# A change to a kernel

A Trainium2 kernel in raw Bass. Each change is traced through the code before it is run; then its result is given, and at the end why.

## The inputs

From the reference program:

~~~python
D_MODEL = 1024
BATCH = 1
SEQ = 256
DEPTH = 2
CHUNK = 64
HEAD_DIM = 64
ROT_DIM = HEAD_DIM // 4
ROPE_THETA = 500000.0
N_HEADS_A = 6
N_HEADS_B = 5
N_HEADS_C = 5
WIDTH_A = N_HEADS_A * HEAD_DIM
WIDTH_B = N_HEADS_B * HEAD_DIM
WIDTH_C = N_HEADS_C * HEAD_DIM
MIX_WIDTH = WIDTH_A + WIDTH_B + WIDTH_C
IDX_HEADS = 8
IDX_DIM = 64
TOPK_MAX = 256
PREV_CHUNKS = 8
BAND = (PREV_CHUNKS + 1) * CHUNK
REL_CLIP = 128
Q_BLOCK = 128
N_BRANCH = 3
FFN_HIDDEN = -(-8 * D_MODEL // (3 * 256)) * 256
RMS_EPS = 1e-6
FORGET_BIAS_LO = 2.0
FORGET_BIAS_HI = 6.0
SPLIT_SIZES = (WIDTH_A, WIDTH_A, WIDTH_A, IDX_HEADS * IDX_DIM, IDX_DIM, IDX_HEADS,
               3 * WIDTH_B, 3 * WIDTH_C, N_HEADS_C, N_BRANCH * D_MODEL)
IN_WIDTH = sum(SPLIT_SIZES)
N_MIXERS = 2
MOBA_HEADS = 16
MOBA_BLOCK = 256
MOBA_TOPK = 3
MOBA_Q_CHUNK = 32
DIL_GROUPS = ((128, 1), (512, 4), (2048, 16))
DIL_HEADS_PER_GROUP = 4
DIL_HEADS = DIL_HEADS_PER_GROUP * len(DIL_GROUPS)
DIL_BLOCK = 128
def setup_inputs(seed=0):
    out = dict(first_inputs(seed))
    for name, value in second_inputs(seed + 1).items():
        if name != "x":
            out[name + "_2"] = value
    return out
def setup_inputs(seed=0):
    import zlib
    import numpy as np
    out = dict(_drawn_inputs(seed))
    spreads = {}
    factors = {'ada_b': 3.32, 'norm1_g': 3.155}
    for name, (base, spread) in spreads.items():
        noise = np.random.default_rng([zlib.crc32(name.encode()), seed]).standard_normal(out[name].shape)
        drawn = base * np.exp(spread * noise) if base else spread * noise
        out[name] = __import__('jax').numpy.asarray(drawn.astype(out[name].dtype))
    for name, factor in factors.items():
        out[name] = (out[name] * factor).astype(out[name].dtype)
    return out
~~~

## The kernel

This version passes the check below. Parts that the changes do not touch are left out, as marked.

~~~python
from contextlib import ExitStack
import numpy as np
import concourse.bass as bass
from concourse import mybir
F32 = mybir.dt.float32
F32R = mybir.dt.float32r
I32 = mybir.dt.int32
ALU = mybir.AluOpType
ACT = mybir.ActivationFunctionType
AX_X = mybir.AxisListType.X
P = 128
S = 256
# ... lines 13 to 27 left out
RMS_EPS, LN_EPS = 1e-6, 1e-5
# ... lines 29 to 49 left out
def proj_pieces(j):
    out = []
    for a, b, d in zip(PROJ_SRC, PROJ_SRC[1:], PROJ_DST):
# ... lines 53 to 58 left out
        else:
            out.append([lo - j * PW, d, hi - lo])
# ... lines 61 to 73 left out
POOLED_AT = (1, 5, 10, 14, 19, 23, 28, 32)
BRANCHES = ((0, "C"), (1, "C"), (0, "B"), (0, "A"), (1, "B"), (1, "A"))
BRANCH_K = {"A": (0, (0, 1, 2)), "B": (3, (0, 1, 2)), "C": (5, (3, 4, 5))}
def constants():
# ... lines 78 to 80 left out
    parts = [("ident", np.eye(P)), ("eps", np.tile(np.array([[RMS_EPS, LN_EPS]]), (P, 1)))]
    rot = DH // 4
    inv = np.float32(500000.0) ** (-np.arange(0, rot, 2, dtype=np.float32) / np.float32(rot))
    parts.append(("inv", np.tile(inv.astype(np.float32)[None], (P, 1))))
    parts += [("causal", np.where(d >= 0, 0.0, NEG))]
    parts += [("band", np.where(k // CHUNK <= (P + p) // CHUNK, 0.0, NEG))]
    parts.append(("tri", np.where(P + p <= np.arange(3 * P)[None, :], 1 / SCALE, 0.0)))
    inv2 = (1.0 / (np.float32(10000.0) ** (np.arange(0, DH, 2, dtype=np.float32) / np.float32(DH)))).astype(np.float32)
    for t in range(NT):
        ang = ((t * P + p).astype(np.float32) * inv2[None]).astype(np.float32).astype(np.float64)
        parts.append((f"cc{t}", np.concatenate([np.cos(ang), np.cos(ang)], 1)))
        parts.append((f"ss{t}", np.concatenate([-np.sin(ang), np.sin(ang)], 1)))
    for g, (window, dil) in enumerate(DIL):
        parts.append((f"dil{g}", np.where((d >= 0) & (d <= window) & (d % dil == 0), 0.0, NEG)))
    at, cols = {}, 0
    for name, a in parts:
        at[name] = (cols, cols + a.shape[1])
        cols += a.shape[1]
    return np.concatenate([a for _, a in parts], 1).astype(np.float32), at
class Signal:
    def __init__(self, sem, name, book):
        self.sem, self.name, self.known, self.new = sem, name, book[0], book[1]
# ... lines 103 to 107 left out
    def at(self, event):
        return self.known[self.name, event] if self.known else 1
def plan():
    chunks, stream = [], []
    count = {"w": 0, "ada": 0, "vec": 0}
    pair = [0]
    def dilated_out(key, cc):
        c = dict(key=key, kind="gemm", pair=pair[0] % 2, ncols=CW, units=[])
        pair[0] += 1
        for k0, step, order in DIL_TILES:
# ... lines 118 to 120 left out
            c["units"].append(u)
        chunks.append(c)
        return c
    def chunk(key, src, row0, ktiles, col0, ncols, steps=None):
        c = dict(key=key, kind="gemm", pair=pair[0] % 2, ncols=ncols, units=[])
        pair[0] += 1
        for k0 in range(0, ktiles, UNIT_K):
# ... lines 128 to 131 left out
            c["units"].append(u)
        chunks.append(c)
        return c
    def tile_chunk(key, tiles):
        c = dict(key=key, kind="gemm", pair=pair[0] % 2, ncols=CW, units=[])
        pair[0] += 1
        for name, l, n in tiles:
            c["units"].append(dict(kind="w", index=count["w"], n=UNIT_K, ncols=CW, src=("tiles", name, l, n)))
            count["w"] += 1
        chunks.append(c)
# ... lines 142 to 146 left out
    def ada(l, c):
        units = []
        for i in range(KT // UNIT_K):
            units.append(dict(kind="ada", index=count["ada"], l=l, c=c, i=i))
            count["ada"] += 1
        return dict(key=("ada", l, c), kind="ada", units=units, bank=FIRST_BANK.get((l, c), c % 2))
    def norm1_g(l, half):
        return vec(("norm1_g", l, half), ("norm1_g", l), half * CW)
    def ada_vecs(l, c):
        vs = [vec(("ada_b", l, c), ("ada_b", l), c * CW)]
        if c in (2, 3):
            vs.append(norm1_g(l, c - 2))
        if c in (8, 9):
            vs.append(vec(("norm2_g", l, c - 8), ("norm2_g", l), (c - 8) * CW))
        return vs
    def put(c, vec_args=None):
        stream.extend(c["units"][:-1])
        if vec_args:
            stream.append(vec(*vec_args))
        stream.append(c["units"][-1])
    def phase(parts, adas, summed=True, lead=0, tail=0, carried=()):
        units = [(l, c, n) for l, c in adas for n in range(KT // UNIT_K)]
        made = {}
        total = sum(2 if args[0][0] == "fft" else -(-args[3] // UNIT_K) for _, args in parts) - lead - tail
        seen = sent = 0
        for vec_args, args in parts:
            done = []
            c = tile_chunk(*args) if args[0][0] == "fft" else chunk(*args)
            for n, u in enumerate(c["units"]):
                if vec_args and n == len(c["units"]) - 1:
                    stream.append(vec(*vec_args))
                stream.append(u)
                seen += 1
                while sent * total < (seen - lead) * len(units) and sent < len(units):
                    l, a, i = units[sent]
                    if i == 0:
                        made[l, a] = ada(l, a)
                    last_ = i == KT // UNIT_K - 1
                    if last_ and summed:
                        stream.extend(ada_vecs(l, a))
                    stream.append(made[l, a]["units"][i])
                    if last_:
                        done.append(made[l, a])
                    sent += 1
            if vec_args == parts[0][0] and args == parts[0][1]:
                chunks.extend(carried)
            if summed:
                chunks.extend(done)
        return list(made.values())
    scale0, shift0, scale1, shift1 = first = [ada(0, c) for c in (2, 0, 3, 1)]
    chunks.extend(first)
    stream.extend(scale0["units"] + shift0["units"])
    for l in range(DEPTH):
        parts = []
        for j in range(N_PROJ):
            n = min(PW, PROJ_W - j * PW)
            parts.append(((("b_in", l, j), ("b_in", l), j * PW, n), (("proj", l, j), ("w_in", l), 0, KT, j * PW, n)))
        if l == 0:
            (vec0, args0), (vec1, args1) = parts[:2]
            c0, c1 = chunk(*args0), chunk(*args1)
            stream.extend(c0["units"][0:2] + scale1["units"][0:2] + c1["units"][0:1] + scale1["units"][2:4] + shift1["units"][0:1])
            stream.extend(c1["units"][1:2] + shift1["units"][1:4])
            for c, v in ((c0, vec0), (c1, vec1)):
# ... lines 210 to 216 stand in the diff
        for cc, b in BRANCHES:
            k0, at = BRANCH_K[b]
            parts.append((None, (("branch", l, cc, b), ("w_branch", l), k0 * P, 3, cc * CW, CW,
                                 [[[(at[0], 0)], [(at[1], 1)]], [[(at[2], 0)]]])))
        late = phase(parts, [(l, 8), (l, 9)] if l == 0 else [], summed=False, tail=4)
        for cc in range(D // CW):
            put(chunk(("wout", l, cc), ("w_out", l), 0, KT, cc * CW, CW))
            if cc == 0:
                for a in late:
                    stream.extend(ada_vecs(*a["key"][1:]))
                chunks.extend(late)
        parts = []
        parts.append((None, (("ffg", l, 0), ("w_ffn_in", l), 0, KT, 0, CW)))
        parts.append((None, (("ffu", l, 0), ("w_ffn_in", l), 0, KT, FFN, CW)))
        for n in range(CW // P, FFN // P):
            parts.append((None, (("fft", l, n), [("w_ffn_tiles", l, n), ("w_ffn_tiles", l, FFN // P + n)])))
        if l + 1 < DEPTH:
            parts.append((None, (("ffo", l, 0), ("w_ffn_out", l), 0, FFN // P, 0, CW)))
            phase(parts, [(l, 10), (l, 11)] + [(l + 1, c) for c in range(5)], lead=SPLIT, tail=9)
        else:
            phase(parts, [(l, 10), (l, 11)], lead=SPLIT, tail=8)
        if l + 1 < DEPTH:
            rest = chunk(("ffo", l, 1), ("w_ffn_out", l), 0, FFN // P, CW, CW)
            gate1 = ada(l + 1, 5)
            for n, u in enumerate(rest["units"]):
                stream.append(u)
                if n % 2 and n // 2 < len(gate1["units"]):
                    if n // 2 == len(gate1["units"]) - 1:
                        stream.extend(ada_vecs(l + 1, 5))
                    stream.append(gate1["units"][n // 2])
            continue
        for cc in range(D // CW):
            put(chunk(("ffo", l, cc), ("w_ffn_out", l), 0, FFN // P, cc * CW, CW))
    stream.extend(vec(("final_g", h), ("final_g",), h * CW) for h in range(2))
    for i in range(2):
        heads = (MOBA_H, DIL_H)[i]
        w = 3 * heads * DH
        for j in range(-(-w // CW)):
            n = min(CW, w - j * CW)
            put(chunk(("qkv", i, j), (("moba_w_qkv", "dil_w_qkv")[i],), 0, KT, j * CW, n))
        for cc in range(2):
            put(dilated_out(("wo", i, cc), cc) if i else chunk(("wo", i, cc), ("moba_w_o",), 0, heads * DH // P, cc * CW, CW))
# ... lines 259 to 267 left out
    for kind in ("ada", "w"):
# ... lines 269 to 271 left out
    for c in chunks:
        place = c["pair"] if c["kind"] == "gemm" else ("ada", c["bank"])
# ... lines 274 to 289 left out
def program(nc, ctx, dram, out, cat, book):
# ... lines 291 to 298 left out
    ada_ring = [i for i in ring if i["kind"] == "ada"]
# ... lines 300 to 312 left out
    def place(name, shape, dt=F32, at=None):
# ... lines 314 to 317 left out
        top.append(offset + size)
# ... lines 319 to 348 left out
        t, at = place(name, shape, at=free_at[0])
# ... lines 350 to 458 left out
    product = signal("product")
    drained = signal("drained")
# ... lines 461 to 493 left out
        return (l, c) not in FIRST_BANK and ADA_HOME[l][c] != "mod"
    def ada_done_by(u):
        if (u["l"], u["c"], u["i"]) in PE_UNITS:
            return ada_multiplied
        return ada_pooled if u["home"] == "mod" else ada_used
    def vec_ready(e, name):
        v = vec_of[name]
        e.wait_ge(vec_in[v["index"] % NV], 16 * (v["index"] // NV + 1))
        return VEC[:, v["index"] % NV, 0:v["ncols"]]
    vectors = [i for i in stream if i["kind"] == "vec"]
    last_unit = {c["key"]: c["units"][-1]["index"] for c in chunks if c["kind"] == "gemm"}
    def freed_by(vec):
        what, *ix = vec["name"]
        if what in ("norm1_g", "norm2_g"):
            return drained, ("ada", ix[0], ix[1] + (2 if what == "norm1_g" else 8))
        if what in ("ada_b", "b_in", "b_gate"):
            return drained, ({"ada_b": "ada", "b_in": "proj", "b_gate": "gate"}[what], *ix)
        return vec_used, vec["name"]
    pooled = [i for i in ada_ring if i["home"] == "mod"]
    low_order = [(u["l"], u["c"]) for u in ada_ring if u["i"] == 0 and in_two(u["l"], u["c"])]
    low_slot = {chunk_: n % 2 for n, chunk_ in enumerate(low_order)}
    block = ctx.enter_context(nc.Block())
    @block.sync
    def _(sp):
        sp.dma_start(COND, dram["c"].rearrange("b (p k) -> (b p) k", p=P)).then_inc(c_in, 16)
        sp.dma_start(CON[:, 0:n_early], dram["constants"][:, 0:n_early]).then_inc(const_in, 16)
        for item in stream:
            if item["kind"] == "vec":
                n = item["index"]
                if n >= NV:
                    signal_, event = freed_by(vectors[n - NV])
                    sp.wait_ge(signal_.sem, signal_.at(event))
                (name, *ix), col0, ncols = item["src"]
                a = dram[name]
                row = (a[ix[0]:ix[0] + 1, :] if ix else a.rearrange("(a n) -> a n", a=1))[:, col0:col0 + ncols]
                sp.dma_start(VEC[:, n % NV, 0:ncols], row.to_broadcast([P, ncols])).then_inc(vec_in[n % NV], 16)
                continue
            old = item["evicts"]
            if item["kind"] == "ada" and item["home"] == "mod" and item["turn"]:
                continue
            if old is not None and old["kind"] == "w":
                sp.wait_ge(lo_ready.sem, lo_ready.at((old["index"], old["n"] - 1)))
            elif old is not None:
# ... lines 537 to 543 stand in the diff
                if (l, c, i) == (0, 4, 0):
                    sp.dma_start(CON[:, n_early:n_const], dram["constants"][:, n_early:n_const]).then_inc(late_const_in, 16)
                if (l, c, i) == (0, 0, 1):
                    for t in range(NT):
                        sp.dma_start(X[:, t, :], dram["x"][0, t * P:(t + 1) * P, :]).then_inc(x_in[t], 16)
                src = dram["ada_w"][l].rearrange("(p k) n -> p k n", p=P)[:, i * UNIT_K:(i + 1) * UNIT_K, c * CW:(c + 1) * CW]
                sp.dma_start(ada_raw(item), src).then_inc(ada_in[item["home"]][item["slot"]], 16)
            else:
                if item["src"][0] == "tiles":
                    _, name, l, tile = item["src"]
                    n, ncols = UNIT_K, CW
                    a = dram[name][l, tile].rearrange("p (k n) -> p k n", k=UNIT_K)
                else:
                    src, row0, n, col0, ncols = item["src"]
                    step = item["step"] if "step" in item else 1
                    a = tile_rows(src)[row0:row0 + ((n - 1) * step + 1) * P, col0:col0 + ncols].rearrange("(k p) n -> p k n", p=P)[:, ::step, :]
                key = item["index"]
                if key == dil_at:
                    sp.wait_ge(masked.sem, masked.at((DEPTH - 1, HI + HB + HC - 1)))
                    a0, b0 = cat["dil0"][0], cat["dil2"][1]
                    sp.dma_start(DILM[:, :, :], dram["constants"][:, a0:b0].rearrange("p (g k) -> p g k", g=3)).then_inc(dil_in, 16)
                sp.dma_start(RAW[:, item["slot"], 0:n, 0:ncols], a).then_inc(raw_in[item["slot"]], 16)
        for t in range(NT):
            if t == 0:
                sp.wait_ge(rows.sem, rows.at(("h", ("end2", 1), 0, 1)))
                sp.dma_start(out[0, 0:P, :], X[:, 0, :]).then_inc(out_in, 16)
                continue
            for half in range(2):
                sp.wait_ge(vec_used.sem, vec_used.at(("ln_mlp_b", 1, half)))
                if half:
                    sp.wait_ge(pool_made.sem, pool_made.at("last rows"))
                sp.dma_start(out[0, P:S, half * CW:(half + 1) * CW], X[:, 1, half * CW:(half + 1) * CW]).then_inc(out_in, 16)
        sp.wait_ge(out_in, 16 * (NT + 1))
    @block.gpsimd
    def _(pool):
        first_gate = by_key["gate", 0, 0]["units"][0]["index"]
        sums_left = list(pooled)
        def modulation_sum(u):
            pool.wait_ge(act_side.sem, act_side.at(("scaled", u["index"])))
            total = MOD[:, u["c"] * CW:(u["c"] + 1) * CW]
            for k in range(UNIT_K):
                kt = u["i"] * UNIT_K + k
                if kt == 0:
# ... lines 587 to 602 left out
        for u in (i for i in ring if i["kind"] == "w"):
# ... lines 604 to 616 left out
            if u["index"] - first_gate in POOLED_AT:
                modulation_sum(sums_left.pop(0))
# ... lines 619 to 625 left out
    def _(pe):
        todo = [c for c in chunks]
        def values_drained(i):
            if i == 0:
                pe.wait_ge(act_side.sem, act_side.at("values"))
            else:
                pe.wait_ge(drained.sem, drained.at(("qkv", i, first_values(i) + 1)))
        def pair_free(c):
# ... lines 634 to 648 left out
            else:
                pe.wait_ge(drained.sem, drained.at(c["before"]))
        def unit(c, i, A, tiles=range(NT), only=None, amid=None):
            u = c["units"][i]
            if i == 0 and tiles[0] == 0 and not only and c["before"] is not None:
# ... lines 654 to 673 left out
            elif i == len(c["units"]) - 1:
                ins.then_inc(product.sem, product.mark(("first tile", c["key"])))
        def tile_free(c, i):
# ... lines 677 to 679 left out
            elif what == "fft" and l == 0:
# ... lines 681 to 684 left out
            elif what == "fft" and i == 0:
                pe.wait_ge(rows.sem, rows.at(("gate tile", l, n)))
            elif what == "fft":
                pe.wait_ge(drained.sem, drained.at(c["before"]))
            elif i == 0:
# ... lines 690 to 707 left out
        def turned_product(key, between=None):
            c = todo.pop(0)
# ... lines 710 to 714 left out
        def ending(A, following=None):
            c = todo.pop(0)
# ... lines 717 to 736 left out
        def beginning(tag, src, ready, A):
            c = todo.pop(0)
# ... lines 739 to 760 left out
        def gemms(A, n=None, until=None):
            while todo and (todo[0]["key"][0] in until or todo[0]["kind"] == "ada"):
                c = todo.pop(0)
                if c["kind"] == "ada":
# ... lines 765 to 779 left out
        def sums():
            while todo and todo[0]["kind"] == "ada":
                ada_sum(todo.pop(0))
        def turn_and_start(tag, src, ready, A, ntiles=KT, turned_before=0, between=None):
            n_groups = -(-ntiles // 2)
            c = todo.pop(0)
            for n in range(n_groups + 1):
                if between and n == 2:
                    ada_sum(between)
                if turned_before <= n < n_groups:
                    turn(tag, src, range(n_groups), n, ready, ntiles)
                if n:
                    pe.wait_ge(turned_lo.sem, turned_lo.at((tag, n - 1)))
                    unit(c, n - 1, A)
        def wide(tag, following):
            c = todo.pop(0)
            for i in range(len(c["units"])):
                pe.wait_ge(turned_lo.sem, turned_lo.at((tag, 0, 1) if i < CW // P // 2 else (tag, "tile", 2 * i + 1)))
                unit(c, i, AT)
            sums()
            ending(AT, following)
        def attention(tag, heads, src, weave, pipe):
            real = lambda h: 0 <= h < len(heads) and heads[h]["kind"] != "I"
            def weigh_pair(h):
                if real(h) and h % 2:
                    bank = BANK[pipe["tp"][h - 1]]
                    pe.wait_ge(p_turned.sem, p_turned.at((tag, h)))
                    values = [heads[h - 1 + n]["v"] for n in range(2)]
                    turned_probs = [pipe["pt"][:, (h - 1 + n) % pipe["n_pt"], :] for n in range(2)]
                    for n in range(2):
                        pe.matmul(bank[n * DH:(n + 1) * DH, 0:S], src[:, 0, values[n]:values[n] + DH], turned_probs[n][:, 0:S], start=True, stop=False)
                    for n in range(2):
                        ins = pe.matmul(bank[n * DH:(n + 1) * DH, P:S], src[:, 1, values[n]:values[n] + DH], turned_probs[n][:, S:S + P], start=False, stop=True)
                    ins.then_inc(headed.sem, headed.mark((tag, h)))
            def turn_head(h):
                if real(h):
                    pe.wait_ge(evened.sem, evened.at((tag, h)))
                    if h % 2 and pipe["tp"][h - 1] == pipe["tp"][h]:
                        pe.wait_ge(p_turned.sem, p_turned.at((tag, h - 1)))
                    elif real(h - 2) and pipe["tp"][h - 2] == pipe["tp"][h]:
                        pe.wait_ge(turned_lo.sem, turned_lo.at((("o", tag), (h - HI) // 2 - 1)))
                    bank = BANK[pipe["tp"][h]]
                    for at, cols in ((0, slice(S, S + P)), (P, slice(0, P)), (2 * P, slice(P, S))):
                        ins = pe.transpose(bank[:, at:at + P], SM[:, h % N_SM, cols], con("ident"))
                    ins.then_inc(p_in_psum.sem, p_in_psum.mark((tag, h)))
            for k in range(len(heads) + pipe["weigh"]):
                h = k - pipe["score"]
                if 0 <= h < len(heads) and h % 2 == 0:
                    pe.wait_ge(qk_turned.sem, qk_turned.at((tag, h // 2)))
# ... lines 829 to 835 stand in the diff
                        rows_ = slice(n * DH, (n + 1) * DH)
                        pe.matmul(score_bank(h + n)[:, 0:S], pipe["qk"][rows_, slot, P:S], kk[rows_, :], start=True, stop=True)
                    for n in range(2):
                        rows_ = slice(n * DH, (n + 1) * DH)
                        pe.matmul(score_bank(h + n)[:, S:S + P], pipe["qk"][rows_, slot, 0:P], kk[rows_, 0:P], start=True, stop=True)\
                            .then_inc(scored.sem, scored.mark((tag, h + n)))
                if k < len(heads) and k % 2 == 0:
                    one, two = heads[k], heads[k + 1]
                    assert one["kind"] == "I" or two["k"] - one["k"] == two["q"] - one["q"] == DH
                    if k >= 2:
                        pe.wait_ge(qk_turned.sem, qk_turned.at((tag, k // 2 - 1)))
                    with_k = one["kind"] != "I" or one["h"] == 0
                    if one["kind"] == "I" and one["h"] == 0:
                        pe.wait_ge(act_side.sem, act_side.at(("keys", tag)))
                    for what, at in (("q", 0), ("k", S))[:2 if with_k else 1]:
                        for t in range(NT):
                            cols = KEY2[:, t, :] if one[what] == two[what] else src[:, t, one[what]:one[what] + 2 * DH]
                            ins = pe.transpose(BANK[TQ][:, at + t * P:at + (t + 1) * P], cols, con("ident"))
                    ins.then_inc(qk_in_psum.sem, qk_in_psum.mark((tag, k // 2)))
                turn_head(k - pipe["turn"])
                weave(k, lambda: weigh_pair(k - pipe["weigh"]))
        def last_attention(i):
            tag, out, heads = ("two", i), ("o2", i), heads_two(i)
            n_pairs = len(heads) // 2
            for _ in range(first_values(i) - 2):
                c = todo.pop(0)
                for n in range(len(c["units"])):
                    unit(c, n, HT)
            keys, *values = (todo.pop(0) for _ in range(3))
            product_ = todo.pop(0)
            assert product_["key"] == ("wo", i, 0)
            def turn_pair(p):
                one, two = heads[2 * p:2 * p + 2]
                assert two["k"] - one["k"] == two["q"] - one["q"] == DH
                pe.wait_ge(drained.sem, drained.at(("qkv", i, (one["k"] + 2 * DH - 1) // CW)))
                if p:
                    pe.wait_ge(qk_turned.sem, qk_turned.at((tag, p - 1)))
                for what, at in (("q", 0), ("k", S)):
                    for t in range(NT):
                        ins = pe.transpose(BANK[TQ][:, at + t * P:at + (t + 1) * P], QKV[:, t, one[what]:one[what] + 2 * DH], con("ident"))
                ins.then_inc(qk_in_psum.sem, qk_in_psum.mark((tag, p)))
            def score_pair(p):
# ... lines 878 to 890 left out
            def turn_probs(p):
# ... lines 892 to 897 left out
                if (i, p) == (0, 2):
                    pe.wait_ge(drained.sem, drained.at(("qkv", i, first_values(i))))
                elif p >= 2:
# ... lines 901 to 938 left out
            lead = (0, 2)[i]
            value_units(0, lead)
            for p in range(1, n_pairs):
                turn_pair(p)
                value_units(lead + p - 1, lead + p)
# ... lines 944 to 993 left out
        scale0, shift0, scale1, shift1 = (todo.pop(0) for _ in range(4))
# ... lines 995 to 1031 left out
        for l in range(DEPTH):
            n1_rows = lambda t, half: (rows, ("h", ("n1", 1), t, half))
            n2_rows = lambda t, half, l=l: (rows, ("h", ("n2", l), t, half))
            if l == 0:
                tag = ("n1", l)
                c0, c1 = todo.pop(0), todo.pop(0)
# ... lines 1038 to 1092 left out
            while todo[0]["key"][0] in ("gate", "branch"):
                todo.pop(0)
# ... lines 1095 to 1098 left out
            ready = lambda g: (drained, ("branch", l, g // 2, "A"))
# ... lines 1100 to 1108 left out
            c = todo.pop(0)
# ... lines 1110 to 1113 left out
            first_turn = lambda l=l: turn_ffn(pe, turned, turned_lo, rows, drained, ("a", l), 0, CW // P, BANK, TQ, TP, O, con)
            for n in range(CW // P, FFN // P):
                turned_product(("fft", l, n), first_turn if n == CW // P else None)
                sums()
            wide(("a", l), (("n1", 1), O, n1_rows) if l + 1 < DEPTH else (("x", 0), X, x_rows(0)))
        for i in range(2):
            beginning(("x", i), X, x_rows(i), HT)
            last_attention(i)
            m_rows = lambda t, half, i=i: (vec_used, ("ln_mix_b", i, half)) if t else (rows, ("h", ("mid", i), 0, half))
            ending(HT, (("m", i), X, m_rows))
            beginning(("m", i), X, m_rows, HT)
            first_turn = lambda i=i: turn_ffn(pe, turned, turned_lo, rows, drained, ("a2", i), 0, CW // P, BANK, TQ, TP, O, con)
            for n in range(CW // P, DFF // P, 2):
                turned_product(("mit", i, n))
                if n == CW // P:
                    first_turn()
            wide(("a2", i), (("x", 1), X, x_rows(1)) if i == 0 else None)
        assert not todo
    def product_ready(e, key):
        c = by_key[key]
        if c["kind"] == "ada":
            e.wait_ge(product.sem, product.at(key))
            return [BANK[SB_[c["bank"]]]]
        e.wait_ge(unit_used.sem, unit_used.at(last_unit[key]))
        return [BANK[2 * c["pair"] + t] for t in range(NT)]
    def tile_product(e, key, i):
        c = by_key[key]
        e.wait_ge(unit_used.sem, unit_used.at(c["units"][i]["index"]))
        return BANK[2 * c["pair"] + i]
    def pair_parts(p):
        if p == 2:
            return (BT[2], 0, DH), (BT[3], DH, P)
        return (((BT[0], BT[1], None, BT[4], BT[5], HT[:, 0], HT[:, 1], HT[:, 2])[p], 0, P),)
    def pair_banks(key):
        return [BANK[2 * by_key[key]["pair"] + t] for t in range(NT)]
    def tile_ready(e, key, t):
        if t == 0:
            e.wait_ge(product.sem, product.at(("first tile", key)))
        else:
            e.wait_ge(unit_used.sem, unit_used.at(last_unit[key]))
        return BANK[2 * by_key[key]["pair"] + t]
    @block.scalar
    def _(act):
# ... lines 1157 to 1162 stand in the diff
            for k in range(UNIT_K):
                kt = u["i"] * UNIT_K + k
                part = ada_raw(u)[:, k, :]
                ins = act.activation(part if kt else total, part, ACT.Copy, scale=COND[:, kt:kt + 1])
            ins.then_inc(act_side.sem, act_side.mark(("scaled", u["index"])))
        def load_pooled(u):
            act.wait_ge(ada_pooled.sem, ada_pooled.at(u["evicts"]["index"]))
            src = dram["ada_w"][u["l"]].rearrange("(p k) n -> p k n", p=P)[:, u["i"] * UNIT_K:(u["i"] + 1) * UNIT_K, u["c"] * CW:(u["c"] + 1) * CW]
            act.dma_start(ada_raw(u), src).then_inc(ada_in["mod"][0], 16)
        def prep(upto):
            while done[0] < min(upto, len(w_units)):
                u = w_units[done[0]]
                s, n, w = u["index"] % NH, u["n"], u["ncols"]
                raw_ready(act, u)
                if u["index"] >= NH:
                    act.wait_ge(unit_used.sem, unit_used.at(u["index"] - NH))
                act.activation(HI_[:, s, 0:n, 0:w], RAW[:, u["slot"], 0:n, 0:w], ACT.Copy)\
# ... lines 1180 to 1186 stand in the diff
        def bring_exp_table():
            act.activation(NMR[:, 0:1], con("eps")[:, 0:1], ACT.Exp)
        def prep_chunk(key, ahead=NH):
            prep(last_unit[key] + 1 + ahead)
        def turn_hi(tag, A, ntiles=KT, order=None, part=slice(None)):
            for m, g in list(enumerate(order or range(-(-ntiles // 2))))[part]:
                n = min(2, ntiles - 2 * g)
                act.wait_ge(turned.sem, turned.at((tag, g)))
                act.activation(A[:, 2 * g:2 * g + n, 0, :], BANK[(TQ, TP)[m % 2]][:, 0:n * S].rearrange("p (k s) -> p k s", k=n),
                               ACT.Copy).then_inc(turned_hi.sem, turned_hi.mark((tag, g)))
        def first_hi(half):
            act.wait_ge(rows.sem, rows.at(("columns", half)))
            g = 2 * half + 1
            act.wait_ge(turned.sem, turned.at((("n1", 0), g)))
            for k in (2 * g, 2 * g + 1):
                part = BANK[TP][:, k % 2 * S:(k % 2 + 1) * S]
                ins = act.activation(part, part, ACT.Identity, scale=GAINED[:, k:k + 1], bias=SHIFT[:, k:k + 1])
            ins.then_inc(act_side.sem, act_side.mark(("whole", half)))
            for g, (signal_, event) in ((2 * half, (rows, ("whole", half))), (2 * half + 1, (act_side, ("whole", half)))):
                act.wait_ge(signal_.sem, signal_.at(event))
                act.activation(HT[:, 2 * g:2 * g + 2, 0, :], BANK[(TQ, TP)[g % 2]][:, :].rearrange("p (k s) -> p k s", k=2), ACT.Copy)\
                    .then_inc(turned_hi.sem, turned_hi.mark((("n1", 0), g)))
        def unit_rows(half):
            act.wait_ge(rows.sem, rows.at("inverse root"))
            cols = slice(half * CW, (half + 1) * CW)
            for t in range(NT):
                ins = act.activation(O[:, t, cols], X[:, t, cols], ACT.Copy, scale=RR[:, t:t + 1])
            ins.then_inc(act_side.sem, act_side.mark(("unit rows", half)))
        def turn_hi_ffn(tag, j, n):
            for t in range(NT):
                act.wait_ge(turned.sem, turned.at((tag, j, t)))
                act.activation(AT[:, 4 * j:4 * j + n, 0, t * P:(t + 1) * P], BANK[(TQ, TP)[t]][:, 0:n * P].rearrange("p (k s) -> p k s", k=n),
                               ACT.Copy).then_inc(turned_hi.sem, turned_hi.mark((tag, j, t)))
        def hidden_hi(tag, n, h):
            act.wait_ge(rows.sem, rows.at((tag, "hidden", n)))
            act.activation(AT[:, n, 0, :], h, ACT.Copy).then_inc(turned_hi.sem, turned_hi.mark((tag, "hidden", n)))
        def turn_hi_tile(tag, A, n):
            t, half = n // 2, n % 2
            act.wait_ge(turned.sem, turned.at((tag, "tile", n)))
            act.activation(A[:, 4 * half:4 * half + 4, 0, t * P:(t + 1) * P],
                           BANK[(TQ, TP)[n % 2]][:, :].rearrange("p (k s) -> p k s", k=4), ACT.Copy)\
                .then_inc(turned_hi.sem, turned_hi.mark((tag, "tile", n)))
# ... lines 1229 to 1232 left out
                act.wait_ge(act_side.sem, act_side.at(("squares", tag, 0)))
            for t in tiles:
                ins = act.activation(SQ[:, t, :], banks[t][:, :] if banks else X[:, t, half * CW:(half + 1) * CW], ACT.Square,
                                     accum_out=STAT[:, 2 * half + t:2 * half + t + 1])
            ins.then_inc(act_side.sem, act_side.mark(("squares", tag, half) if len(tiles) == NT else ("squares", tag, half, *tiles)))
        def keep_rows(tag, half, banks):
            for t in range(NT):
                ins = act.activation(X[:, t, half * CW:(half + 1) * CW], banks[t][:, :], ACT.Copy)
            ins.then_inc(act_side.sem, act_side.mark(("kept", tag, half)))
        def bring_root_table(tag):
            act.activation(NMR[:, 0:1], con("eps")[:, 0:1], ACT.Sqrt).then_inc(act_chain.sem, act_chain.mark(("table", tag)))
        def root(tag, dst, src, eps, scale):
            act.wait_ge(rows.sem, rows.at(("var", tag)))
            act.activation(dst, src, ACT.Sqrt, scale=scale, bias=con("eps")[:, eps:eps + 1])\
                .then_inc(act_side.sem, act_side.mark(("root", tag)))
        def across_norm(key, tag, rms, next_tag):
            m = min(SPLIT, len(by_key[key]["units"]))
            upto = last_unit[key] + 1 + NH - m
            prep(upto)
            if rms:
                act.wait_ge(act_side.sem, act_side.at(("squares", tag, 0)))
                for t in range(NT):
                    ins = act.activation(STAT[:, 4 + t:5 + t], STAT[:, t:t + 1], ACT.Identity, scale=1.0 / D, bias=con("eps")[:, 0:1])
                ins.then_inc(act_side.sem, act_side.mark(("half mean", tag)))
            bring_root_table(tag)
            for t in range(NT):
                if rms:
                    squares(tag, 1, (rows, ("x", key, t)), (t,), pair_banks(key) if tag == "final" else None)
                    act.wait_ge(act_side.sem, act_side.at(("half mean", tag)))
                    act.wait_ge(act_side.sem, act_side.at(("squares", tag, 1, t)))
                    act.activation(RSTD[:, t:t + 1], STAT[:, 2 + t:3 + t], ACT.Sqrt, scale=1.0 / D, bias=STAT[:, 4 + t:5 + t])\
                        .then_inc(act_side.sem, act_side.mark(("root", (tag, t))))
                else:
                    root((tag, t), RSTD[:, t:t + 1], MV[:, 2 * t + 1:2 * t + 2], 1, 1.0)
                for half in range(2):
                    prep(upto + min(m, 2 * t + half + 1))
                    if next_tag is not None:
                        turn_hi_tile(next_tag, HT, 2 * t + half)
        def pair_hi(l, h):
            p = (h - HI) // 2
            act.wait_ge(headed.sem, headed.at((l, h)))
            for part, lo, hi in pair_parts(p):
# ... lines 1275 to 1280 stand in the diff
            ins.then_inc(evened.sem, evened.mark((tag, h)))
        def attention(tag, heads, weave, pipe):
            for k in range(len(heads) + pipe["turn"]):
                weave(k)
                if k < len(heads) and k % 2 == 0:
                    hd, p = heads[k], k // 2
                    bank = BANK[TQ]
                    slot = pipe["qk"][:, p % pipe["n_qk"], :]
                    act.wait_ge(qk_in_psum.sem, qk_in_psum.at((tag, p)))
                    if p >= pipe["n_qk"]:
                        act.wait_ge(scored.sem, scored.at((tag, 2 * (p - pipe["n_qk"]) + 1)))
                    if hd["kind"] == "I":
                        if hd["h"] == 0:
                            act.activation(KIT[:, :], bank[:, S:2 * S], ACT.Copy)\
                                .then_inc(act_chain.sem, act_chain.mark(("kit", tag)))
                        act.activation(slot[:, 0:S], bank[:, 0:S], ACT.Copy)\
                            .then_inc(qk_turned.sem, qk_turned.mark((tag, p)))
                    else:
                        act.activation(slot, bank[:, :], ACT.Copy)\
                            .then_inc(qk_turned.sem, qk_turned.mark((tag, p)))
                if HI <= k - pipe["score"] - 1 < len(heads):
                    even_probs(tag, k - pipe["score"] - 1)
                h = k - pipe["score"]
                if 0 <= h < len(heads) and heads[h]["kind"] == "I":
                    act.wait_ge(scored.sem, scored.at((tag, h)))
                    score = score_bank(h)[:, 0:3 * P]
                    act.activation(score, score, ACT.Relu).then_inc(exped.sem, exped.mark((tag, h)))
                elif 0 <= h < len(heads):
                    act.wait_ge(masked.sem, masked.at((tag, h)))
                    m = 2 * h
                    act.activation(SM[:, h % N_SM, S:S + P], SM[:, h % N_SM, S:S + P], ACT.Exp, bias=NM[:, m:m + 1], scale=-1.0,
                                   accum_out=RS[:, m:m + 1])
                    act.activation(SM[:, h % N_SM, 0:S], SM[:, h % N_SM, 0:S], ACT.Exp, bias=NM[:, m + 1:m + 2], scale=-1.0,
                                   accum_out=RS[:, m + 1:m + 2]).then_inc(exped.sem, exped.mark((tag, h)))
                h = k - pipe["turn"]
                if h >= HI and h % 2:
                    pair_hi(tag, h)
        def last_attention(i):
            tag, heads = ("two", i), heads_two(i)
            units = lambda n: prep(value_unit(i, n) + 1)
            def qk_copy(p):
                act.wait_ge(qk_in_psum.sem, qk_in_psum.at((tag, p)))
# ... lines 1323 to 1446 left out
        for l in range(DEPTH):
# ... lines 1448 to 1457 left out
            for j in range(N_PROJ):
# ... lines 1459 to 1470 left out
                if (l, j) == (1, 0):
                    act.wait_ge(ada_used.sem, ada_used.at(by_key["ada", 1, 5]["units"][-1]["index"]))
                    bias_rows(1)
            first = by_key[("gate", l, 0)]["units"][0]["index"]
            def gate_tanh(j, l=l):
                act.wait_ge(drained.sem, drained.at(("gate", l, j)))
# ... lines 1477 to 1504 left out
            squares(("n2", l), 0, (drained, ("wout", l, 0)), banks=pair_banks(("wout", l, 0)))
# ... lines 1506 to 1526 left out
            squares(following, 0, (drained, ("ffo", l, 0)), banks=pair_banks(("ffo", l, 0)))
# ... lines 1528 to 1554 left out
    def _(dve):
# ... lines 1556 to 1570 left out
        ada_units = [(n, i) for n, i in enumerate(ring) if i["kind"] == "ada" and ada_done_by(i) is ada_used]
        ada_done = [0]
        ada_pending = []
        ada_order = [c["key"] for c in chunks if c["kind"] == "ada"]
        ada_drained = []
        in_two_done = []
        def may_begin(l, c):
            bank = by_key["ada", l, c]["bank"]
            earlier = [key for key in ada_order[:ada_order.index(("ada", l, c))] if by_key[key]["bank"] == bank]
            return not earlier or earlier[-1] in ada_drained
        def ada_upto(n):
            while ada_done[0] < len(ada_units) and ada_units[ada_done[0]][0] < n:
# ... lines 1583 to 1591 left out
                partial = BANK[SB_[by_key["ada", u["l"], u["c"]]["bank"]]][:, :]
# ... lines 1593 to 1606 left out
                if u["i"] == KT // UNIT_K - 1 and in_two(u["l"], u["c"]):
# ... lines 1608 to 1611 left out
                    in_two_done.append(("ada", u["l"], u["c"]))
                    ins = v.tensor_tensor(SUM_LO[:, low_slot[u["l"], u["c"]], :], partial, SUM_HI[:, cols].bitcast(F32), ALU.subtract)
                tell(ins, ada_used, u["index"])
        def ada_drain(key):
# ... lines 1616 to 1619 left out
            ada_drained.append(key)
            name = {2: "norm1_g", 3: "norm1_g", 8: "norm2_g", 9: "norm2_g"}.get(c)
            if name is None:
                tell(v.tensor_tensor(MOD[:, cols], bank[:, :], b, ALU.add), drained, key)
# ... lines 1624 to 1626 left out
            tell(v.scalar_tensor_tensor(MOD[:, cols], bank[:, :], 1.0, g, ALU.add, ALU.mult), drained, key)
# ... lines 1628 to 1634 left out
        def after(key):
            i = order.index(key) + 1
            while i < len(order) and order[i][0] == "ada":
# ... lines 1638 to 1695 left out
        def across_rms(key, gain, factor, tag, coef, shift, next_tag):
# ... lines 1697 to 1703 left out
            def norm(t):
                first, second = pair_banks((*key[:2], 0))[t], pair_banks(key)[t]
                if coef is not None:
                    ins = v.tensor_tensor(second[:, :], X[:, t, CW:2 * CW], MOD[:, coef + CW:coef + 2 * CW], ALU.mult)
                    if t:
                        tell(ins, drained, key)
# ... lines 1710 to 1806 left out
        for l in range(DEPTH):
            if l == 0:
# ... lines 1809 to 1813 left out
                ada_drained.extend(("ada", 0, c) for c in (2, 0, 3, 1))
# ... lines 1815 to 1835 left out
            for j in range(N_PROJ):
# ... lines 1837 to 1844 left out
                tell(ins, drained, key)
# ... lines 1846 to 1888 left out
            def weave(k, l=l):
# ... lines 1890 to 1896 left out
                elif 4 <= k < 4 + HC:
# ... lines 1898 to 1904 left out
            def late(k, pair_out, l=l):
# ... lines 1906 to 1909 left out
                if u > 0 and u % 4 == 0:
# ... lines 1911 to 1915 left out
                    tell(v.tensor_tensor(GATES[:, 1, j * CW:(j + 1) * CW], banks[1][:, :], b, ALU.add), drained, key)
# ... lines 1917 to 1928 left out
            def branch_out(cc, b, l=l):
# ... lines 1930 to 1938 left out
                if b == "C":
                    tell(ins, drained, key)
# ... lines 1941 to 1944 left out
                tell(ins, drained, key)
# ... lines 1946 to 1953 left out
            def add_to_x(key, gain, factor, tag, coef):
# ... lines 1955 to 1962 left out
                tell(ins, drained, key)
# ... lines 1964 to 1977 left out
            tell(ins, drained, kg)
# ... lines 1979 to 1983 left out
            tell(ins, drained, ku)
            after(ku)
            for n in range(CW // P, FFN // P):
# ... lines 1987 to 1999 left out
                if l:
                    tell(both_parts(u, tile_product(dve, key, 1)), drained, key)
# ... lines 2002 to 2014 left out
        def residual(key):
# ... lines 2016 to 2021 left out
            tell(ins, drained, key)
# ... lines 2023 to 2056 left out
        def last_attention(i):
            tag, heads = ("two", i), heads_two(i)
            nh = len(heads)
            def project(j):
# ... lines 2061 to 2079 left out
                tell(ins, drained, key)
# ... lines 2081 to 2198 left out
def turn_ffn(pe, turned, turned_lo, rows, drained, tag, j, n, BANK, TQ, TP, O, con):
    signal_, event = (drained, ("ffu", tag[1], j)) if tag[0] == "a" else (rows, (*tag, j))
# ... lines 2201 to 2241 left out
~~~

## The check

Each version is built for the chip and then run in the instruction-level simulator with its race detector on. The run must end, and the outputs must be finite and agree with the reference within bounds. A version can fail by a data race, a semaphore race, a deadlock, NaN or inf, wrong values, a read of memory that it has not written, or a refusal by the build. The simulator fills memory that was never written with NaN and refuses most reads of bytes that still belong to an earlier tile. The race detector takes semaphore waits and drains, with what follows from them, as order. Queue order serves between TensorE's matmuls and transposes, except in the row-tile case below; on another engine it does not order a compute instruction's write after an earlier compute instruction's read, whatever the distance. It also counts as data races, when nothing orders them, two engines on one PSUM bank and 32-partition quadrant, reads included; two matmuls from different row tiles of one tiling mode into one bank and quadrant; and two Pool instructions in which different Q7 cores both read or both write the same 16 partitions, the cores being counted from each operand's start partition. A wait on an engine's compute instruction covers its earlier compute instructions. Most reads of SBUF or PSUM bytes last written under another tensor's name are refused, padding included.

## Change 1, to the kernel above

~~~diff
--- before.py
+++ after.py
@@ -210,7 +210,7 @@
                 stream.extend((c["units"][2], vec(*v), c["units"][3]))
             phase(parts[2:], [(l, c) for c in (4, 5, 6, 7)])
         else:
-            phase(parts, [(l, c) for c in (6, 7, 8, 9)], lead=9, carried=[gate1])
+            phase(parts, [(l, c) for c in (8, 6, 9, 7)], lead=9, carried=[gate1])
         parts = []
         for j in range(N_GATE):
             parts.append(((("b_gate", l, j), ("b_in", l), GATE + j * CW), (("gate", l, j), ("w_in", l), 0, KT, GATE + j * CW, CW)))
@@ -537,7 +537,7 @@
                 sp.wait_ge(ada_done_by(old).sem, ada_done_by(old).at(old["index"]))
             if item["kind"] == "ada":
                 l, c, i = item["l"], item["c"], item["i"]
-                if (l, c, i) == (1, 6, 0):
+                if (l, c, i) == (1, 8, 0):
                     sp.wait_ge(drained.sem, drained.at(("ffo", 0, 1)))
                 if (l, c, i) in ((0, 10, 0), (1, 10, 0)):
                     sp.wait_ge(unit_used.sem, unit_used.at(last_unit["branch", l, 1, "B"]))
@@ -829,7 +829,7 @@
                     if h:
                         pe.wait_ge(masked.sem, masked.at((tag, h - 1)))
                     else:
-                        pe.wait_ge(drained.sem, drained.at(("ada", tag, (7, 9)[tag])))
+                        pe.wait_ge(drained.sem, drained.at(("ada", tag, 7)))
                     slot = h // 2 % pipe["n_qk"]
                     kk = KIT[:, :] if heads[h]["kind"] == "I" else pipe["qk"][:, slot, S:2 * S]
                     for n in range(2):
@@ -1157,6 +1157,7 @@
         w_units = [i for i in ring if i["kind"] == "w"]
         done = [0]
         first_gate = by_key["gate", 0, 0]["units"][0]["index"]
+        scaled_later = []
         def scale_pooled(u):
             act.wait_ge(ada_in["mod"][0], 16 * (u["turn"] + 1))
             total = MOD[:, u["c"] * CW:(u["c"] + 1) * CW]
@@ -1180,7 +1181,9 @@
                     .then_inc(hi_ready.sem, hi_ready.mark(u["index"]))
                 done[0] += 1
                 n = u["index"] - first_gate
-                if n in POOLED_AT:
+                if n == POOLED_AT[-2]:
+                    scaled_later.append(pooled[-2])
+                elif n in POOLED_AT:
                     scale_pooled(pooled[POOLED_AT.index(n)])
                 if n - 2 in POOLED_AT[:-1]:
                     load_pooled(pooled[POOLED_AT.index(n - 2) + 1])
@@ -1275,6 +1278,10 @@
                 ins = act.activation(part[lo:hi, 0, :], BANK[ONE["tp"][h - 1]][lo:hi, 0:S], ACT.Copy)
             ins.then_inc(turned_hi.sem, turned_hi.mark((("o", l), p)))
         def even_probs(tag, h):
+            even_rows(tag, h)
+            while scaled_later:
+                scale_pooled(scaled_later.pop())
+        def even_rows(tag, h):
             act.wait_ge(rows.sem, rows.at(("inverse sums", tag, h)))
             for m, cols in ((2 * h, slice(S, S + P)), (2 * h + 1, slice(0, S))):
                 ins = act.activation(SM[:, h % N_SM, cols], SM[:, h % N_SM, cols], ACT.Copy, scale=RR[:, m:m + 1])
~~~

### Trace

1. The hunks in order.
- `phase(...)` for layer 1 streams ada chunks 8, 6, 9, 7 in place of 6, 7, 8, 9. This touches ring order, vec order, score banks (`c % 2`) and `low_slot`.
- The SP wait on `("ffo", 0, 1)` moves from unit (1,6,0) to (1,8,0).
- PE's first score of layer 1 waits for `("ada", 1, 7)` in place of `("ada", 1, 9)`.
- ACT gains the list `scaled_later`.
- At `n == POOLED_AT[-2]` (28), `prep` stores `pooled[-2]` in that list and does not scale it.
- `even_probs` becomes a wrapper. It calls `even_rows`, then scales whatever the list holds.

2. New stream order in numbers. Four units make an ada chunk (`units[0:4]`), so `UNIT_K` is 2. Taking 8 projection chunks as a working figure (`N_PROJ` is not printed), `total` is 32 - 9 = 23, against 16 ada units. The test `sent * 23 < (seen - 9) * 16` gives:
- chunk 8 at seen 10, 11, 12, 14
- (6,0) at 15, (6,1) at 17, (6,2) at 18, (6,3) at 20
- (9,0) at 21, (9,3) at 25
- (7,0) at 27, (7,3) at 31

Chunk 8 is therefore appended after projection 3, chunk 6 after projection 4, chunk 9 after 6 and chunk 7 after 7. The order of `chunks` agrees with the stream.

3. Banks. The old order alternated 0,1,0,1. The new one gives 0,0,1,1. Can DVE start chunk 6 in bank 0 while chunk 8 still lies there? `may_begin` searches `ada_order` for the last earlier chunk of that bank and asks for it in `ada_drained`. That list comes from `chunks`, so 6 waits for 8 and 7 waits for 9. PE waits come from `c["before"]`, which the loop over chunks derives by place `("ada", bank)`. Neither hard-codes the old order.

4. Could this gating hang the ring? Only (6,0), at seen 15, enters before the last weight unit of projection 3 (seen 16). (6,1) comes after that unit, so SP can issue everything projection 3 needs even if (6,0) sits unused, provided (6,0)'s own slot is free. Its slot comes from an older unit, and chunk 8 may begin as soon as bank 0's earlier user is drained. DVE then drains projection 3 and chunk 8, and chunk 6 proceeds. The same shape recurs with (7,0) at 27 against projection 6, which ends at 28. The body of `ada_upto` after its `while` is left out, so how it leaves on a refused start is unseen.

5. `SUM_LO` has two slots, given by `low_slot` in ring order. The sequence is 4, 5, 8, 6, 9, 7, so 9 reuses the slot of 8 and 7 reuses that of 6. Formerly a slot's previous user also had the same bank, so `may_begin` protected it. Does that still hold? `ada_upto` goes through `ada_units` in order. Chunk 9 follows chunk 6, and 6 began only after 8 was drained, so 9 cannot overwrite bytes PE still reads for 8. Chunk 7 begins after 9 is drained, and drains follow chunk order, so 6 is drained too. Chunk 8 takes 4's slot after 4 (same bank) is drained. Chunk 6 takes 5's slot: 5 is carried after projection 0, ahead of 8's drain. All four reuses are ordered.

6. Vec ring. Chunk 8 brings `ada_b` and `norm2_g` before its last unit, and then `b_in` of projection 3 follows. `freed_by` uses event names: `norm2_g` half 0 gives `("ada", 1, 8)`, still correct. For a hang, `b_in` of projection 3 would have to evict a vector of chunk 8, which needs only two slots. `NV` is left out. The old order put the same two-vector groups beside `b_in` vectors for chunks 8 and 9, so the ring already had to hold such a group.

7. SP wait. (1,8,0) is now the first of the sixteen units, and SP issues in order, so the `ffo` drain precedes all of them. Leaving the wait at (1,6,0) would have let 8 load early; the hunk moves it.

8. Score banks. Attention writes `score_bank(0)` and `score_bank(1)` after `drained` reaches `("ada", tag, 7)`. In layer 1 the drains run 8, 6, 9, 7 on one engine, so event 7 covers the last users of both banks, 6 and 7. In layer 0 the value is still 7, as `(7, 9)[0]`. A wait left at 9 would have missed 7.

9. Deferred scaling: what sits at n = 28? The six gate chunks have 4 units each, n = 0 to 23. Each branch chunk has 2 units, n = 24 to 35. So n = 28 is the first unit of `(0, "B")`, and `pooled` has 8 entries, with `pooled[6]` third in its chunk. Its load is issued at n = 25 (23 + 2). Its old scaling was at 28. `load_pooled(pooled[7])` is at n = 30, and it waits for `ada_pooled` of `pooled[6]`.

10. Suspicion: if ACT reaches n = 30 before any `even_probs`, does it stop? Pool's `modulation_sum(pooled[6])` waits for `act_side` `("scaled", ...)`, which ACT would issue only later. ACT would then wait for Pool for ever. The new code therefore needs one `even_probs` call between n = 28 and n = 30. In ACT's `attention`, `weave(k)` runs first, then the copies, then `even_probs` for each k with head index at least HI. Nearly every late k has one. The hang needs a single weave to prep 28 through 30, or 28 to be prepared after the last head. The ACT weave and the calls outside it are left out. Units are prepared up to `NH` ahead of PE, and C branch units are interleaved with later heads, so 28 falling among the probability heads is plausible. The printed lines do not prove it.

11. Does the delay of Pool starve ACT before it reaches `even_probs`? Pool stops at its unit 28 until the scaling. `even_rows` waits for DVE `inverse sums`, which needs scores from PE. Prep of 28 required `unit_used` of 28 - NH only, so PE still holds prepared units and need not yet have 29. No printed wait in `even_rows` names a unit past 28.

12. Data in the deferral. The raw bytes of `pooled[6]` stay until `load_pooled(pooled[7])`, which waits for the Pool sum. The unit is not i = 0, so each `activation` works in place on `part`, behind `ada_in["mod"][0]` at 16 × (turn + 1). That semaphore cannot pass the turn early, since the next load waits. `act_side` values are recorded at the new position through `mark`, and ACT increments in order. In-place Copy with a `[P,1]` scale is the same legal instruction as before.

13. List handling. `scaled_later` is local to the ACT body and empties with `pop`. In layer 1, n lies far beyond 28, so it stays empty; `pooled[-2]` and `POOLED_AT[-2]` are the same position 6. `pooled[7]` at n = 32 is still scaled directly, after the load at 30.

14. Weighing. The reordering is followed by generated waits, and both hard-coded places were changed to match. The riskiest new access is the late in-place scaling of `pooled[6]`, closed by `load_pooled`'s wait on `ada_pooled`. The remaining danger is a hang if no head falls between units 28 and 30, which no printed line shows. A pass is the forecast, with deadlock as the main alternative.

Verdict before the run: it passes the check (chance of passing: 69 in 100).

### Result

The version passed the check.

## Why change 1 passed

A near version failed with a data race:

~~~text
PsumBankConflict: PSUM bank conflict (core 0): PE WRITE(bank5) and the earlier DVE READ(bank5) both use PSUM bank 5, partitions 0-31, and nothing orders them: the earlier instruction is DVE instruction #670 and engine PE is only synchronized with DVE instructions through #669.
Prior Instruction I-16503 : DVE TensorTensor wait:S[product]>=24 out=[dt.float32@mod_rows_66_set+3584:[[6144, 128], [1, 512]]] in=[dt.float32@bank5_set:[[512, 128], [1, 512]], dt.float32@row_vectors_58_set+2048:[[2560, 128], [1, 512]]] op=AluOpType.add  update:S[drained]++1
[cut]
~~~

From that version to this one:

~~~diff
--- before.py
+++ after.py
@@ -830,5 +830,5 @@
                         pe.wait_ge(masked.sem, masked.at((tag, h - 1)))
                     else:
-                        pe.wait_ge(drained.sem, drained.at(("ada", tag, (7, 9)[tag])))
+                        pe.wait_ge(drained.sem, drained.at(("ada", tag, 7)))
                     slot = h // 2 % pipe["n_qk"]
                     kk = KIT[:, :] if heads[h]["kind"] == "I" else pipe["qk"][:, slot, S:2 * S]
~~~

The easiest break was the guard before layer 1's first scores. The stream is now `[(l, c) for c in (8, 6, 9, 7)]` and banks follow `c % 2`, so chunk 7 is the last to be drained and shares its bank with 9. DVE drains in chunk order. A wait on an engine's compute instruction covers its earlier compute instructions, so `drained.at(("ada", tag, 7))` covers 8, 6 and 9 too.

The near version kept `(7, 9)[tag]`, which for layer 1 names chunk 9's drain, and that comes before chunk 7's. Its message fits chunk 7: the earlier DVE instruction is a `TensorTensor` add, the plain form in `ada_drain`, writing `mod_rows` at +3584 = 7 × 512, with rows of 6144 = 12 × 512. It reads bank5. PE "is only synchronized with DVE instructions through #669", one short of #670. The PE instruction is not printed; it is likely the first score matmul into `score_bank(1)`.

The deciding rule, two engines on one PSUM bank and quadrant without order, is in the message. The Trainium skill's PSUM page says the same of the chip: such an overlap raises `PSUM_COLLISION`, and software must guard by bank and quadrant.

The trace in hindsight. The forecast was right. Step 8 decided it: "A wait left at 9 would have missed 7" is exactly what the near version's run shows. The recount agrees: 32 − 9 = 23; chunk 8 at 10, 11, 12, 14; chunk 7 from 27 to 31; 24 gate units, so n = 28 opens `(0, "B")`; loads at 25 and 30. Step 2 assumed 8 projection chunks. Steps 3, 4, 6 and 10 rested on left-out lines: the `before` loop, the body of `ada_upto`, `NV` and the ACT weave. The message's row of 2560 = 5 × 512 implies five vector slots. The pass settles the doubts of steps 4, 6 and 10 in the simulator: no hang from ring gating, vector slots or the deferred scaling.

To carry over. When a change reorders work that drains PSUM banks, find every hard-coded wait that names the last drain, and check that it names the one now issued last on that engine for each bank the waiting engine writes next.
